# A change to a kernel

A Trainium2 kernel in Tile. Each change is traced through the code before it is run; then its result is given, and at the end why.

## The inputs

From the reference program:

~~~python
D_MODEL = 1024
BATCH = 1
SEQ = 256
DEPTH = 2
N_MIXERS = 2
N_HEADS = 16
HEAD_DIM = D_MODEL // N_HEADS
MOBA_BLOCK = 256
MOBA_TOPK = 3
Q_CHUNK = 32
ROPE_THETA = 10000.0
CONV_WIDTH = 3
D_FF = 2816
RMS_EPS = 1e-6
NEG_INF = -1e30
N_CONV_LAYERS = (DEPTH + 1) // 2
N_ATTN_LAYERS = DEPTH // 2
kernel_name = "hybrid_shortconv_moba_convffn"
_drawn_inputs = setup_inputs
def setup_inputs(seed: int = 0) -> dict:
    key = jax.random.key(seed)
    ks = jax.random.split(key, 16)
    D = D_MODEL
    f32 = jnp.float32
    def nrm(k, shape, scale):
        return jax.random.normal(k, shape, dtype=f32) * scale
    return {
        "x": nrm(ks[0], (BATCH, SEQ, D), 1.0),
        "mix_norm": 1.0 + nrm(ks[1], (DEPTH, D), 0.02),
        "sc_w_in": nrm(ks[2], (N_CONV_LAYERS, D, 3 * D), D ** -0.5),
        "sc_w_conv": nrm(ks[3], (N_CONV_LAYERS, CONV_WIDTH, D), CONV_WIDTH ** -0.5),
        "sc_w_out": nrm(ks[4], (N_CONV_LAYERS, D, D), D ** -0.5),
        "moba_w_qkv": nrm(ks[5], (N_ATTN_LAYERS, D, 3 * D), D ** -0.5),
        "moba_w_o": nrm(ks[6], (N_ATTN_LAYERS, D, D), D ** -0.5),
        "ffn_norm": 1.0 + nrm(ks[7], (DEPTH, D), 0.02),
        "ffn_w_up": nrm(ks[8], (DEPTH, D, 2 * D_FF), D ** -0.5),
        "ffn_w_conv": nrm(ks[9], (DEPTH, CONV_WIDTH, 2 * D_FF), CONV_WIDTH ** -0.5),
        "ffn_w_down": nrm(ks[10], (DEPTH, D_FF, D), D_FF ** -0.5),
        "final_norm": 1.0 + nrm(ks[11], (D,), 0.02),
    }
def setup_inputs(seed=0):
    import zlib
    import numpy as np
    out = dict(_drawn_inputs(seed))
    spreads = {}
    factors = {'ffn_norm': 3.469, 'final_norm': 2.827}
    for name, (base, spread) in spreads.items():
        noise = np.random.default_rng([zlib.crc32(name.encode()), seed]).standard_normal(out[name].shape)
        drawn = base * np.exp(spread * noise) if base else spread * noise
        out[name] = __import__('jax').numpy.asarray(drawn.astype(out[name].dtype))
    for name, factor in factors.items():
        out[name] = (out[name] * factor).astype(out[name].dtype)
    return out
~~~

## The kernel

This version passes the check below. Lines that stand in the diff are not repeated here, as marked.

~~~python
from contextlib import ExitStack
import numpy as np
import concourse.bass as bass
import concourse.tile as tile
from concourse import mybir
from concourse._compat import with_exitstack
F32 = mybir.dt.float32
F32R = mybir.dt.float32r
AF = mybir.ActivationFunctionType
ALU = mybir.AluOpType
P = 128
D = 1024
T = 256
DFF = 2816
NH = 16
HD = 64
ND = D // P
NF = DFF // P
# ... lines 19 to 34 stand in the diff
    for layer in range(2):
        if layer == 1:
            plan += [("v", h, c) for h in range(2) for c in range(4)]
            for p in range(ND):
                plan += [("q", p), ("k", p)]
            plan += [("o", p) for p in range(ND)]
        for j in range(NF):
            plan += [("up", layer, 0, j), ("up", layer, 1, j)]
            if j >= LAG_FFN:
                plan.append(("down", layer, j - LAG_FFN))
        plan += [("down", layer, j) for j in range(NF - LAG_FFN, NF)]
    return plan
# ... lines 47 to 130 stand in the diff
            S.activation(xh, xslice(m), AF.Copy, scale=gain(i, m))
            V.scalar_tensor_tensor(
# ... lines 133 to 150 stand in the diff
            E.matmul(ps[:, 0, :], ones, nm.acc[:, h, :], start=h == 0, stop=h == 1)
        if cols:
            for t in range(2):
                for h in range(2):
                    E.matmul(
                        ps[:, 1, t : t + 1],
                        nm.acc[:, h, t * P : (t + 1) * P],
                        ones[:, 0:1],
                        start=False,
                        stop=h == 1,
                        skip_group_check=True,
                    )
        n = T + 2 if cols else T
        rms = ap_.tile([P, T + 2], F32, name=f"rms{i}", tag="rms", bufs=1)
        ss = ps.rearrange("p a t -> p (a t)")[:, :n]
        mean = ap_.tile([P, T + 2], F32, name=f"mean{i}", tag="mean", bufs=1)
        V.tensor_scalar(mean[:, :n], ss, 1.0 / D, EPS, op0=ALU.mult, op1=ALU.add)
        S.activation(rms[:, :n], mean[:, :n], AF.Sqrt)
        nm.r = ap_.tile([P, T + 2], F32, name=f"rstd{i}", tag="rstd", bufs=2)
        V.reciprocal(nm.r[:, :n], rms[:, :n])
# ... lines 171 to 199 stand in the diff
        def add(self, key, a, first, last, ms=range(ND)):
            wh, wl = unit(key)
            for m in ms:
                s = slice(m * P, (m + 1) * P)
                passes(
                    self.b[m // 2][:, m % 2, :],
                    (wh[:, s], wl[:, s]),
                    a,
# ... lines 208 to 293 stand in the diff
            wh, wl = unit(("v", half, c))
            for k2 in range(2):
                k = 2 * c + k2
                s = slice(k2 * 512, (k2 + 1) * 512)
                for t in range(2):
                    ts_ = slice(t * P, (t + 1) * P)
                    dst = vps[t].rearrange("p a t -> p (a t)")
                    kw = {"skip_group_check": True}
# ... lines 302 to 417 stand in the diff
            )
        (nc.sync if pair % 2 else nc.scalar).dma_start(out[:, 2 * pair : 2 * pair + 2, :], o)
def shape_constants():
    half = HD // 2
    inv = np.float32(10000.0) ** (-np.arange(half, dtype=np.float32) / np.float32(half))
    ang = np.arange(T, dtype=np.float32)[:, None] * inv.astype(np.float32)[None, :]
    cos, sin = np.cos(ang).T, np.sin(ang).T
    c4 = np.concatenate([cos] * 4, 0)
    s4 = np.concatenate([-sin, -sin, sin, sin], 0)
    scale = np.float32(HD**-0.5)
    ropes = np.stack([c4 * scale, s4 * scale, c4, s4], 1).astype(np.float32)
    masks = np.zeros((P, P + T + 2), np.float32)
    masks[:, :P] = np.eye(P)
    row, col = np.arange(P)[:, None], np.arange(P)[None, :]
    masks[:, 2 * P : 3 * P] = np.where(col <= row, 0.0, NEG)
    for h in range(2):
        masks[:, P + T + h] = (np.arange(P) // 32) % 2 == h
    return ropes, masks
def kernel(**inputs):
    import concourse.bacc as bacc
    from concourse.bass_utils import run_bass_kernel_spmd
    a = {k: np.asarray(v) for k, v in inputs.items()}
    def columns(w, c):
        return w[:, c].reshape(ND, P, len(c)).transpose(1, 0, 2)
    def head_columns(base, p):
        h = base + 2 * p * HD + np.arange(2 * HD).reshape(2, 2, HD // 2)
# ... lines 444 to 449 stand in the diff
            return a["sc_w_out"][0][key[2] * P : (key[2] + 1) * P]
        if kind == "up":
            return columns(a["ffn_w_up"][key[1]], key[2] * DFF + key[3] * P + np.arange(P))
        if kind == "down":
            return a["ffn_w_down"][key[1]][key[2] * P : (key[2] + 1) * P]
        if kind == "v":
            w = a["moba_w_qkv"][0][:, 2 * D + key[1] * 512 : 2 * D + (key[1] + 1) * 512]
            return w.reshape(ND, P, 512)[2 * key[2] : 2 * key[2] + 2].transpose(1, 0, 2)
# ... lines 458 to 481 stand in the diff
    }
    arrays = {k: np.ascontiguousarray(v) for k, v in arrays.items()}
    nc = bacc.Bacc("TRN2", target_bir_lowering=False, num_devices=1)
    args = [
        nc.dram_tensor(n, v.shape, mybir.dt.from_np(v.dtype), kind="ExternalInput").ap()
        for n, v in arrays.items()
    ]
    args.append(nc.dram_tensor("out", (P, ND, T), F32, kind="ExternalOutput").ap())
    with tile.TileContext(nc) as tc:
        trunk(tc, *args)
    r = run_bass_kernel_spmd(nc, [arrays], core_ids=[0])
    got = np.asarray(r.results[0]["out"])
    return np.ascontiguousarray(got.transpose(2, 1, 0).reshape(1, T, D))
~~~

## The check

Each version is built for the chip and then run in the instruction-level simulator with its race detector on. The run must end, and the outputs must be finite and agree with the reference within bounds. A version can fail by a data race, a semaphore race, a deadlock, NaN or inf, wrong values, a read of memory that it has not written, or a refusal by the build. The simulator fills memory that was never written with NaN and refuses most reads of bytes that still belong to an earlier tile. Tile gives a tile its slot at its first write; tiles of one tag take their slots in the order in which the code first writes them, while other ready work may be reordered; a deadlock over slots is found when the kernel is built. The race detector takes semaphore waits and drains, with what follows from them, as order. Queue order serves between TensorE's matmuls and transposes, except in the row-tile case below; on another engine it does not order a compute instruction's write after an earlier compute instruction's read, whatever the distance. It also counts as data races, when nothing orders them, two engines on one PSUM bank and 32-partition quadrant, reads included; two matmuls from different row tiles of one tiling mode into one bank and quadrant; and two Pool instructions in which different Q7 cores both read or both write the same 16 partitions, the cores being counted from each operand's start partition. A wait on an engine's compute instruction covers its earlier compute instructions. Most reads of SBUF or PSUM bytes last written under another tensor's name are refused, padding included.

## Change 1, to the kernel above

~~~diff
--- before.py
+++ after.py
@@ -19,16 +19,21 @@
 EPS = 1e-6
 NEG = -1e30
 U = 1024
+U0 = 3 * 2 * P
 LAG_MIX = 2
-LAG_FFN = 3
-CHUNK = 2
+LAG_FFN = 4
 NG = 5
+LOADS = 5
+SPLITS = 5
+AHEAD = 3
 NBIG = 10
-NT = 8
+NT = 10
+NPS = 7
 def weight_plan():
-    plan = []
+    plan = [("first", q) for q in range(4)]
     for j in range(ND):
-        plan += [("in", 0, 1, j), ("in", 0, 2, j), ("in", 0, 0, j)]
+        if j:
+            plan += [("in", 0, 1, j), ("in", 0, 2, j), ("in", 0, 0, j)]
         if j >= LAG_MIX:
             plan.append(("out", 0, j - LAG_MIX))
     plan += [("out", 0, j) for j in range(ND - LAG_MIX, ND)]
@@ -47,84 +52,109 @@
 PLAN = weight_plan()
 INDEX = {k: i for i, k in enumerate(PLAN)}
 NU = len(PLAN)
-CHUNKS = [(0, 1), (1, 1), (2, 1), (3, 1)]
-while CHUNKS[-1][0] + CHUNKS[-1][1] < NU:
-    _s = CHUNKS[-1][0] + CHUNKS[-1][1]
-    CHUNKS.append((_s, min(CHUNK, NU - _s)))
-CHUNK_OF = {}
-for _c, (_s, _n) in enumerate(CHUNKS):
-    for _i in range(_n):
-        CHUNK_OF[_s + _i] = (_c, _i)
+WIDTH = [U0 if k[0] == "first" else U for k in PLAN]
+CHUNKS = [[0], [1], [2], [3], [4]]
+while CHUNKS[-1][-1] + 1 < NU:
+    _s = CHUNKS[-1][-1] + 1
+    CHUNKS.append(list(range(_s, min(_s + 2, NU))))
+CHUNK_OF = {u: (c, sum(WIDTH[v] for v in us if v < u)) for c, us in enumerate(CHUNKS) for u in us}
+CHUNK_WIDTH = [sum(WIDTH[u] for u in us) for us in CHUNKS]
+CHUNK_START = [P * sum(CHUNK_WIDTH[:c]) for c in range(len(CHUNKS))]
+class InOrder:
+    def __init__(self, tc, engine):
+        self.tc, self.engine, self.last = tc, engine, None
+    def __getattr__(self, name):
+        f = getattr(self.engine, name)
+        def call(*args, **kw):
+            r = f(*args, **kw)
+            if self.last is not None:
+                self.tc.add_manual_dep(
+                    r.ins,
+                    self.last.name,
+                    mybir.DependencyInfo(
+                        mybir.DependencyClass.NoSync, mybir.DependencyReason.DATA
+                    ),
+                    reason="issue order",
+                )
+            self.last = r.ins
+            return r
+        return call
 @with_exitstack
-def trunk(ctx: ExitStack, tc: tile.TileContext, x, wall, small, ropes, masks, out):
+def trunk(ctx: ExitStack, tc: tile.TileContext, x, wall, gains, small, ropes, masks, out):
     nc = tc.nc
-    V, S, G, E = nc.vector, nc.scalar, nc.gpsimd, nc.tensor
+    V, S, G, E = (InOrder(tc, e) for e in (nc.vector, nc.scalar, nc.gpsimd, nc.tensor))
     cp = ctx.enter_context(tc.tile_pool(name="cp", bufs=1))
-    wp = ctx.enter_context(tc.tile_pool(name="wp", bufs=3))
+    wp = ctx.enter_context(tc.tile_pool(name="wp", bufs=LOADS))
     ap_ = ctx.enter_context(tc.tile_pool(name="act", bufs=2))
     pp = ctx.enter_context(tc.tile_pool(name="pp", bufs=4, space=bass.MemoryType.PSUM))
     xt = [cp.tile([P, 2, T], F32, name=f"xt{i}") for i in range(4)]
-    sm = cp.tile([P, NG * ND + 3 * ND + 2 * 3 * 2 * NF], F32, name="sm")
+    gn_c = cp.tile([P, NG * ND], F32, name="gn_c")
+    sm = cp.tile([P, 3 * ND + 2 * 3 * 2 * NF], F32, name="sm")
     rope_c = cp.tile([P, 4, T], F32, name="rope_c")
     mk = cp.tile([P, P + T + 2], F32, name="mk")
     ones = cp.tile([P, P], F32, name="ones")
     def gain(i, m):
-        return sm[:, i * ND + m : i * ND + m + 1]
+        return gn_c[:, i * ND + m : i * ND + m + 1]
     def mix_tap(t, j):
-        o = NG * ND + t * ND + j
+        o = t * ND + j
         return sm[:, o : o + 1]
     def ffn_tap(layer, t, half, j):
-        o = NG * ND + 3 * ND + ((layer * 3 + t) * 2 + half) * NF + j
+        o = 3 * ND + ((layer * 3 + t) * 2 + half) * NF + j
         return sm[:, o : o + 1]
     state = {"dma": 0, "split": 0}
     raw, hi, lo = {}, {}, {}
-    def load_chunk(c):
-        s, n = CHUNKS[c]
-        raw[c] = wp.tile([P, n * U], F32, name=f"raw{c}", tag="raw", bufs=5)
-        nc.sync.dma_start(
-            raw[c], wall[s * P * U : (s + n) * P * U].rearrange("(p f) -> p f", p=P)
-        )
-    def split_chunk(c):
-        n = CHUNKS[c][1]
-        hi[c] = wp.tile([P, n * U], F32R, name=f"hi{c}", tag="hi")
-        lo[c] = wp.tile([P, n * U], F32R, name=f"lo{c}", tag="lo")
-        S.activation(hi[c], raw[c], AF.Copy)
-        V.tensor_sub(lo[c], raw[c], hi[c].bitcast(F32))
-    def ahead(u, loads, splits):
-        c = CHUNK_OF[min(u, NU - 1)][0]
-        while state["dma"] < min(len(CHUNKS), c + loads + 1):
-            load_chunk(state["dma"])
-            state["dma"] += 1
-        while state["split"] < min(len(CHUNKS), c + splits + 1):
-            split_chunk(state["split"])
-            state["split"] += 1
+    def load_chunk():
+        c = state["dma"]
+        state["dma"] += 1
+        w = CHUNK_WIDTH[c]
+        raw[c] = wp.tile([P, w], F32, name=f"raw{c}", tag="raw", bufs=LOADS)
+        s = CHUNK_START[c]
+        nc.sync.dma_start(raw[c], wall[s : s + P * w].rearrange("(p f) -> p f", p=P))
+    def split_next():
+        u = state["split"]
+        if u >= NU:
+            return
+        state["split"] += 1
+        c, o = CHUNK_OF[u]
+        while state["dma"] <= min(c + LOADS - 1, len(CHUNKS) - 1):
+            load_chunk()
+        w = WIDTH[u]
+        src = raw[c][:, o : o + w]
+        hi[u] = wp.tile([P, w], F32R, name=f"hi{u}", tag="hi", bufs=SPLITS)
+        lo[u] = wp.tile([P, w], F32R, name=f"lo{u}", tag="lo", bufs=SPLITS)
+        S.activation(hi[u], src, AF.Copy)
+        V.tensor_sub(lo[u], src, hi[u].bitcast(F32))
     def unit(key):
         u = INDEX[key]
-        ahead(u, 4, 1)
-        c, i = CHUNK_OF[u]
-        return hi[c][:, i * U : (i + 1) * U], lo[c][:, i * U : (i + 1) * U]
-    state["dma"] = 1
-    nc.scalar.dma_start(sm, small)
-    for i in range(4):
-        nc.scalar.dma_start(xt[i], x[:, 2 * i : 2 * i + 2, :])
-        if i == 0:
-            load_chunk(0)
-    nc.gpsimd.dma_start(rope_c, ropes)
-    nc.gpsimd.dma_start(mk, masks)
-    ident = mk[:, 0:P]
-    causal1 = mk[:, P : P + T]
-    causal0 = causal1[:, P:T]
-    hmask = [mk[:, P + T + h : P + T + h + 1] for h in range(2)]
-    V.memset(ones, 1.0)
+        while state["split"] <= u:
+            split_next()
+        return hi[u], lo[u]
+    tasks = []
+    def spawn(*gens):
+        tasks.extend(gens)
+    def slot(splits=1):
+        for _ in range(splits):
+            split_next()
+        for g in list(tasks):
+            if next(g, StopIteration) is StopIteration:
+                tasks.remove(g)
     def bank(name, tag="b"):
         return pp.tile([P, 2, T], F32, name=name, tag=tag, bufs=4)
     class Norm:
-        pass
+        def __init__(self):
+            self.xh, self.xl, self.acc = [None] * ND, [None] * ND, None
     def xslice(m):
         return xt[m // 2][:, m % 2, :]
-    def prep(i, pair, nm):
-        if not hasattr(nm, "xh"):
-            nm.xh, nm.xl, nm.acc = [None] * ND, [None] * ND, None
+    def square(i, pair, nm):
+        sq = ap_.tile([P, 2, T], F32, name=f"sq{i}_{pair}", tag="big", bufs=NBIG)
+        S.activation(sq, xt[pair], AF.Square)
+        if pair == 0:
+            nm.acc = sq
+        else:
+            acc = ap_.tile([P, 2, T], F32, name=f"acc{i}_{pair}", tag="big", bufs=NBIG)
+            G.tensor_add(acc, nm.acc, sq)
+            nm.acc = acc
+    def scaled(i, pair, nm):
         for m in (2 * pair, 2 * pair + 1):
             xh = ap_.tile([P, T], F32R, name=f"xh{i}_{m}", tag=f"xh{m}", bufs=1)
             xl = ap_.tile([P, T], F32R, name=f"xl{i}_{m}", tag=f"xl{m}", bufs=1)
@@ -133,18 +163,12 @@
                 xl, xslice(m), gain(i, m), xh.bitcast(F32), op0=ALU.mult, op1=ALU.subtract
             )
             nm.xh[m], nm.xl[m] = xh, xl
+    def prep(i, pair, nm):
+        scaled(i, pair, nm)
         square(i, pair, nm)
-    def square(i, pair, nm):
-        if pair == 0:
-            nm.acc = None
-        sq = ap_.tile([P, 2, T], F32, name=f"sq{i}_{pair}", tag="big", bufs=NBIG)
-        S.activation(sq, xt[pair], AF.Square)
-        if pair == 0:
-            nm.acc = sq
-        else:
-            acc = ap_.tile([P, 2, T], F32, name=f"acc{i}_{pair}", tag="big", bufs=NBIG)
-            G.tensor_add(acc, nm.acc, sq)
-            nm.acc = acc
+    def sqrt_table():
+        t = ap_.tile([P, 1], F32, name="warm", tag="warm", bufs=1)
+        S.activation(t, ones[:, 0:1], AF.Sqrt)
     def finish_norm(i, nm, squared=False, cols=False):
         ps = bank(f"ss{i}")
         for h in range(2):
@@ -171,29 +195,20 @@
         if squared:
             nm.r2 = ap_.tile([P, T], F32, name=f"rstd2{i}", tag="rstd2", bufs=1)
             V.tensor_mul(nm.r2, nm.r[:, :T], nm.r[:, :T])
-    def passes(dst, w, a, start, stop, last=True):
+    def passes(dst, w, a, start, stop):
         wh, wl = w
         ah, al = a
         kw = {"skip_group_check": True}
         E.matmul(dst, wh, ah, start=start, stop=False, **kw)
         E.matmul(dst, wh, al, start=False, stop=False, **kw)
         E.matmul(dst, wl, ah, start=False, stop=stop, **kw)
-    def project(dsts, keys, nm, together=1):
-        ws = [unit(k) for k in keys]
-        cuts = [(0, 6), (6, 8)] if together > 1 else [(0, 8)]
-        for n, group in enumerate([range(len(dsts))] if together > 1 else [[d] for d in range(len(dsts))]):
-            for a, b in cuts:
-                for d in group:
-                    wh, wl = ws[d]
-                    for k in range(a, b):
-                        s = slice(k * P, (k + 1) * P)
-                        passes(
-                            dsts[d],
-                            (wh[:, s], wl[:, s]),
-                            (nm.xh[k], nm.xl[k]),
-                            start=k == 0 and d == 0,
-                            stop=k == 7,
-                        )
+    def project(dst, w, nm, ks=range(ND), start=True):
+        wh, wl = w
+        for k in ks:
+            s = slice(k * P, (k + 1) * P)
+            passes(
+                dst, (wh[:, s], wl[:, s]), (nm.xh[k], nm.xl[k]), start=start and k == 0, stop=k == ND - 1
+            )
     class Accum:
         def __init__(self, name):
             self.b = [bank(f"{name}{i}", tag="a") for i in range(4)]
@@ -208,86 +223,180 @@
                     start=first and m % 2 == 0,
                     stop=last,
                 )
-    def residual(acc, pair):
-        V.tensor_add(xt[pair], xt[pair], acc.b[pair])
+        def finish(self, keys, parts, then):
+            for pair in range(4):
+                for m in (2 * pair, 2 * pair + 1):
+                    for n, (key, a) in enumerate(zip(keys, parts)):
+                        self.add(key, a, False, n == len(keys) - 1, [m])
+                V.tensor_add(xt[pair], xt[pair], self.b[pair])
+                then(pair)
+                if pair % 2:
+                    slot()
+    def split_act(h, l, v):
+        S.activation(h, v, AF.Copy)
+        V.tensor_sub(l, v, h.bitcast(F32))
+    def half_tile(name):
+        return ap_.tile([P, T], F32, name=name, tag="t", bufs=NT)
+    def pair_tile(name):
+        return ap_.tile([P, 2, T], F32, name=name, tag="big", bufs=NBIG)
+    def split_tiles(name):
+        return tuple(
+            ap_.tile([P, T], F32R, name=name + c, tag="ps" + c, bufs=NPS) for c in "hl"
+        )
     def taps(y, src, w):
         S.activation(y, src, AF.Copy, scale=w(2))
         V.scalar_tensor_tensor(y[:, 1:], src[:, : T - 1], w(1), y[:, 1:], op0=ALU.mult, op1=ALU.add)
         V.scalar_tensor_tensor(y[:, 2:], src[:, : T - 2], w(0), y[:, 2:], op0=ALU.mult, op1=ALU.add)
-    def split_act(v, name, tag, bufs):
-        h = ap_.tile([P, T], F32R, name=name + "h", tag=tag + "h", bufs=bufs)
-        l = ap_.tile([P, T], F32R, name=name + "l", tag=tag + "l", bufs=bufs)
-        S.activation(h, v, AF.Copy)
-        V.tensor_sub(l, v, h.bitcast(F32))
-        return h, l
+    nc.scalar.dma_start(gn_c, gains)
+    for i in range(4):
+        nc.scalar.dma_start(xt[i], x[:, 2 * i : 2 * i + 2, :])
+        load_chunk()
+    nc.gpsimd.dma_start(sm, small)
+    nc.gpsimd.dma_start(rope_c, ropes)
+    nc.gpsimd.dma_start(mk, masks)
+    ident = mk[:, 0:P]
+    causal1 = mk[:, P : P + T]
+    causal0 = causal1[:, P:T]
+    hmask = [mk[:, P + T + h : P + T + h + 1] for h in range(2)]
+    V.memset(ones, 1.0)
+    sqrt_table()
     nm = Norm()
-    for pair in range(4):
-        prep(0, pair, nm)
     acc, ys = Accum("mo"), {}
-    for j in range(ND):
-        cv_ps = bank(f"cv{j}")
-        b_ps = bank(f"b{j}")
-        project([cv_ps[:, 0, :], cv_ps[:, 1, :]], [("in", 0, 1, j), ("in", 0, 2, j)], nm)
-        project([b_ps[:, 0, :]], [("in", 0, 0, j)], nm)
-        if j == 0:
-            finish_norm(0, nm, squared=True)
-        cn = ap_.tile([P, T], F32, name=f"cn{j}", tag="t", bufs=NT)
-        cv = ap_.tile([P, T], F32, name=f"cvs{j}", tag="t", bufs=NT)
-        y = ap_.tile([P, T], F32, name=f"y{j}", tag="t", bufs=NT)
-        V.tensor_mul(cn, cv_ps[:, 0, :], nm.r2)
+    def mix_cv(j, cv_ps, out_y):
+        cn, cv, y = (half_tile(f"{n}{j}") for n in ("cn", "cv", "y"))
+        V.tensor_mul(cn, cv_ps[:, 0, :], nm0.r2)
+        yield
         V.tensor_mul(cv, cv_ps[:, 1, :], cn)
+        yield
         taps(y, cv, lambda t: mix_tap(t, j))
-        G.tensor_mul(y, y, nm.r[:, :T])
-        yb = ap_.tile([P, T], F32, name=f"yb{j}", tag="t", bufs=NT)
-        V.tensor_mul(yb, b_ps[:, 0, :], y)
-        ys[j] = split_act(yb, f"ys{j}", "ps", LAG_FFN + 2)
+        G.tensor_mul(y, y, nm0.r[:, :T])
+        out_y.append(y)
+    def mix_b(j, b_ps, in_y):
+        yield
+        yb = half_tile(f"yb{j}")
+        V.tensor_mul(yb, b_ps[:, 0, :], in_y[0])
+        yield
+        ys[j] = split_tiles(f"ys{j}")
+        split_act(*ys[j], yb)
+    nm0 = nm
+    cv_ps, b_ps = bank("cv0"), bank("b0")
+    dsts = (cv_ps[:, 0, :], cv_ps[:, 1, :], b_ps[:, 0, :])
+    for q in range(4):
+        scaled(0, q, nm)
+        wh, wl = unit(("first", q))
+        for k2 in range(2):
+            for i, dst in enumerate(dsts):
+                s = slice((2 * i + k2) * P, (2 * i + k2 + 1) * P)
+                k = 2 * q + k2
+                passes(
+                    dst, (wh[:, s], wl[:, s]), (nm.xh[k], nm.xl[k]), start=k == 0 and i != 1, stop=k == 7
+                )
+    for q in range(4):
+        split_next()
+        square(0, q, nm)
+    finish_norm(0, nm, squared=True)
+    box = []
+    spawn(mix_cv(0, cv_ps, box))
+    slot()
+    spawn(mix_b(0, b_ps, box))
+    for j in range(1, ND):
+        cv_ps, b_ps, box = bank(f"cv{j}"), bank(f"b{j}"), []
+        project(cv_ps[:, 0, :], unit(("in", 0, 1, j)), nm)
+        spawn(mix_cv(j, cv_ps, box))
+        slot()
+        project(cv_ps[:, 1, :], unit(("in", 0, 2, j)), nm, start=False)
+        slot()
+        project(b_ps[:, 0, :], unit(("in", 0, 0, j)), nm)
+        spawn(mix_b(j, b_ps, box))
+        slot()
         if j >= LAG_MIX:
             acc.add(("out", 0, j - LAG_MIX), ys[j - LAG_MIX], j == LAG_MIX, False)
+            slot()
+    while tasks:
+        slot(0)
     nm = Norm()
-    for pair in range(4):
-        for m in (2 * pair, 2 * pair + 1):
-            for j in range(ND - LAG_MIX, ND):
-                acc.add(("out", 0, j), ys[j], False, j == ND - 1, [m])
-        residual(acc, pair)
-        prep(1, pair, nm)
+    acc.finish(
+        [("out", 0, j) for j in (ND - 2, ND - 1)],
+        [ys[j] for j in (ND - 2, ND - 1)],
+        lambda pair: prep(1, pair, nm),
+    )
     def ffn(layer, nm, i, then):
         acc, ps = Accum(f"fo{layer}"), {}
+        gus = {}
+        def half(j, h, gn, y):
+            V.tensor_mul(gn[:, h, :], gus[j][:, h, :], nm.r[:, :T])
+            yield
+            taps(y[:, h, :], gn[:, h, :], lambda t: ffn_tap(layer, t, h, j))
+        def whole(j):
+            gn, y = pair_tile(f"gn{layer}_{j}"), pair_tile(f"gy{layer}_{j}")
+            s, p = half_tile(f"s{layer}_{j}"), half_tile(f"p{layer}_{j}")
+            a = half(j, 0, gn, y)
+            next(a)
+            yield
+            next(a, None)
+            b = half(j, 1, gn, y)
+            next(b)
+            yield
+            S.activation(s, y[:, 0, :], AF.Silu)
+            next(b, None)
+            yield
+            V.tensor_mul(p, s, y[:, 1, :])
+            yield
+            ps[j] = split_tiles(f"ps{layer}_{j}")
+            split_act(*ps[j], p)
         for j in range(NF):
-            gu = bank(f"gu{layer}_{j}")
-            project(
-                [gu[:, 0, :], gu[:, 1, :]],
-                [("up", layer, 0, j), ("up", layer, 1, j)],
-                nm,
-                together=2 if j == 0 else 1,
-            )
+            gu = gus[j] = bank(f"gu{layer}_{j}")
+            wg, wu = unit(("up", layer, 0, j)), unit(("up", layer, 1, j))
             if j == 0:
+                for ks in ((0, 1), (2, 3), (4, 5), (6, 7)):
+                    project(gu[:, 0, :], wg, nm, ks)
+                    project(gu[:, 1, :], wu, nm, ks, start=False)
+                slot()
                 finish_norm(i, nm)
-            gn = ap_.tile([P, 2, T], F32, name=f"gn{layer}_{j}", tag="big", bufs=NBIG)
-            y = ap_.tile([P, 2, T], F32, name=f"gy{layer}_{j}", tag="big", bufs=NBIG)
-            V.tensor_mul(gn, gu, nm.r[:, None, :T].to_broadcast([P, 2, T]))
-            taps(y[:, 0, :], gn[:, 0, :], lambda t: ffn_tap(layer, t, 0, j))
-            taps(y[:, 1, :], gn[:, 1, :], lambda t: ffn_tap(layer, t, 1, j))
-            s = ap_.tile([P, T], F32, name=f"s{layer}_{j}", tag="t", bufs=NT)
-            S.activation(s, y[:, 0, :], AF.Silu)
-            p = ap_.tile([P, T], F32, name=f"p{layer}_{j}", tag="t", bufs=NT)
-            V.tensor_mul(p, s, y[:, 1, :])
-            ps[j] = split_act(p, f"ps{layer}_{j}", "ps", LAG_FFN + 2)
+                spawn(whole(j))
+                slot()
+            else:
+                project(gu[:, 0, :], wg, nm)
+                spawn(whole(j))
+                slot()
+                project(gu[:, 1, :], wu, nm, start=False)
+                slot()
             if j >= LAG_FFN:
                 acc.add(("down", layer, j - LAG_FFN), ps[j - LAG_FFN], j == LAG_FFN, False)
+                slot()
         for j in range(NF - LAG_FFN, NF - 2):
             acc.add(("down", layer, j), ps[j], False, False)
-        for pair in range(4):
-            for m in (2 * pair, 2 * pair + 1):
-                for j in (NF - 2, NF - 1):
-                    acc.add(("down", layer, j), ps[j], False, j == NF - 1, [m])
-            residual(acc, pair)
-            then(pair)
+            slot()
+        while tasks:
+            slot(0)
+        sqrt_table()
+        acc.finish(
+            [("down", layer, j) for j in (NF - 2, NF - 1)],
+            [ps[j] for j in (NF - 2, NF - 1)],
+            then,
+        )
     nm2 = Norm()
     ffn(0, nm, 1, lambda pair: prep(2, pair, nm2))
     nm = nm2
     vz = [cp.tile([P, NH, P], F32, name=f"vz{t}") for t in range(2)]
+    rope = cp.tile([P, 4, T], F32, name="rope")
     for t in range(2):
         G.memset(vz[t], 0.0)
+    def evac_v(half, vps):
+        for t in range(2):
+            src = vps[t].rearrange("p a t -> p (a t)").rearrange("p (h d) -> p h d", d=HD)
+            for e in range(2):
+                S.activation(
+                    vz[t][:, half * 8 + e : half * 8 + 8 : 2, e * HD : (e + 1) * HD],
+                    src[:, e::2, :],
+                    AF.Copy,
+                    scale=nm.r[:, T + t : T + t + 1],
+                )
+            yield
+    def scale_rope():
+        for i in range(4):
+            G.tensor_mul(rope[:, i, :], rope_c[:, i, :], nm.r[:, :T])
+            yield
     for half in range(2):
         vps = [bank(f"v{half}_{t}") for t in range(2)]
         for c in range(4):
@@ -302,116 +411,132 @@
                     E.matmul(dst, nm.xh[k][:, ts_], wh[:, s], start=k == 0, stop=False, **kw)
                     E.matmul(dst, nm.xl[k][:, ts_], wh[:, s], start=False, stop=False, **kw)
                     E.matmul(dst, nm.xh[k][:, ts_], wl[:, s], start=False, stop=k == 7, **kw)
-        if half == 0:
-            finish_norm(2, nm, cols=True)
-            rope = cp.tile([P, 4, T], F32, name="rope")
-            for i in range(4):
-                V.tensor_mul(rope[:, i, :], rope_c[:, i, :], nm.r[:, :T])
-        for t in range(2):
-            src = vps[t].rearrange("p a t -> p (a t)").rearrange("p (h d) -> p h d", d=HD)
-            for e in range(2):
-                S.activation(
-                    vz[t][:, half * 8 + e : half * 8 + 8 : 2, e * HD : (e + 1) * HD],
-                    src[:, e::2, :],
-                    AF.Copy,
-                    scale=nm.r[:, T + t : T + t + 1],
-                )
+            if half == 0 and c == 3:
+                finish_norm(2, nm, cols=True)
+                spawn(scale_rope())
+            if c == 3:
+                spawn(evac_v(half, vps))
+            slot()
     def rotate(dst, ps, ci, tag):
-        rot = ap_.tile([P, T], F32, name=f"rot{tag}", tag="t", bufs=NT)
+        rot, t1 = half_tile(f"rot{tag}"), half_tile(f"t1{tag}")
         S.activation(rot[0:64, :], ps[64:128, :], AF.Copy)
         S.activation(rot[64:128, :], ps[0:64, :], AF.Copy)
-        t1 = ap_.tile([P, T], F32, name=f"t1{tag}", tag="t", bufs=NT)
         V.tensor_mul(t1, ps, rope[:, ci, :])
         G.tensor_mul(rot, rot, rope[:, ci + 1, :])
+        yield
         V.tensor_add(dst, t1, rot)
-    os_ = [None] * ND
-    def qk(p):
-        ps = bank(f"qk{p}")
-        project([ps[:, 0, :], ps[:, 1, :]], [("q", p), ("k", p)], nm)
-        q = ap_.tile([P, T], F32, name=f"q{p}", tag="t", bufs=NT)
-        k = ap_.tile([P, T], F32, name=f"k{p}", tag="t", bufs=NT)
-        rotate(q, ps[:, 0, :], 0, f"q{p}")
-        rotate(k, ps[:, 1, :], 2, f"k{p}")
-        kz = ap_.tile([P, 2, T], F32, name=f"kz{p}", tag="big", bufs=NBIG)
+    os_, qs, kzs, prs = {}, {}, {}, {}
+    def q_task(p, ps):
+        qs[p] = half_tile(f"q{p}")
+        yield from rotate(qs[p], ps[:, 0, :], 0, f"q{p}")
+    def k_task(p, ps):
+        k = half_tile(f"k{p}")
+        yield from rotate(k, ps[:, 1, :], 2, f"k{p}")
+        kz = kzs[p] = pair_tile(f"kz{p}")
         for h in range(2):
             S.activation(kz[:, h, :], k, AF.Copy, scale=hmask[h])
-        return q, kz
-    def scores(p, q, kz):
-        s0 = bank(f"s0_{p}", tag="a")
-        s1 = bank(f"s1_{p}", tag="a")
+    def scores(p):
+        q, kz = qs.pop(p), kzs.pop(p)
+        s0 = bank(f"s0_{p}", tag="a" if p < ND - 1 else "b")
+        s1 = bank(f"s1_{p}", tag="a" if p < ND - 1 else "b")
         E.matmul(s0[:, :, :P], q[:, 0:P], kz[:, :, :P], start=True, stop=True)
         E.matmul(s1, q[:, P:T], kz, start=True, stop=True)
-        mx = ap_.tile([P, 4], F32, name=f"mx{p}", tag="mx")
-        sm0 = ap_.tile([P, 2, T], F32, name=f"sm0_{p}", tag="big", bufs=NBIG)
-        sm1 = ap_.tile([P, 2, T], F32, name=f"sm1_{p}", tag="big", bufs=NBIG)
-        for h in range(2):
-            for t, (src, dst, msk, n) in enumerate(((s0, sm0, causal0, P), (s1, sm1, causal1, T))):
-                V.tensor_tensor_reduce(
-                    dst[:, h, :n], src[:, h, :n], msk, op0=ALU.add, op1=ALU.max, scale=1.0,
-                    scalar=-3.0e38, accum_out=mx[:, 2 * h + t : 2 * h + t + 1],
-                )
-        nmx = ap_.tile([P, 4], F32, name=f"nmx{p}", tag="nmx")
+        spawn(softmax(p, s0, s1))
+    def softmax(p, s0, s1):
+        sm0, sm1 = pair_tile(f"sm0_{p}"), pair_tile(f"sm1_{p}")
+        mx, nmx, sums, inv = (
+            ap_.tile([P, 4], F32, name=f"{n}{p}", tag=n) for n in ("mx", "nmx", "sums", "inv")
+        )
+        parts = [
+            (2 * h + t, src[:, h, :n], dst[:, h, :n], msk)
+            for h in range(2)
+            for t, (src, dst, msk, n) in enumerate(((s0, sm0, causal0, P), (s1, sm1, causal1, T)))
+        ]
+        for c, src, dst, msk in parts:
+            V.tensor_tensor_reduce(
+                dst, src, msk, op0=ALU.add, op1=ALU.max, scale=1.0, scalar=-3.0e38,
+                accum_out=mx[:, c : c + 1],
+            )
         V.tensor_scalar(nmx, mx, -1.0, None, op0=ALU.mult)
-        sums = ap_.tile([P, 4], F32, name=f"sums{p}", tag="sums")
-        for h in range(2):
-            for t, (dst, n) in enumerate(((sm0, P), (sm1, T))):
-                c = 2 * h + t
-                S.activation(
-                    dst[:, h, :n], dst[:, h, :n], AF.Exp, bias=nmx[:, c : c + 1],
-                    accum_out=sums[:, c : c + 1],
-                )
-        inv = ap_.tile([P, 4], F32, name=f"inv{p}", tag="inv")
+        yield
+        for c, _, dst, _ in parts:
+            S.activation(dst, dst, AF.Exp, bias=nmx[:, c : c + 1], accum_out=sums[:, c : c + 1])
+        yield
         V.reciprocal(inv, sums)
-        for h in range(2):
-            for t, (dst, n) in enumerate(((sm0, P), (sm1, T))):
-                c = 2 * h + t
-                V.tensor_scalar(dst[:, h, :n], dst[:, h, :n], inv[:, c : c + 1], None, op0=ALU.mult)
-        return sm0, sm1
-    def attend(p, sm0, sm1):
+        for c, _, dst, _ in parts:
+            V.tensor_scalar(dst, dst, inv[:, c : c + 1], None, op0=ALU.mult)
+        prs[p] = (sm0, sm1)
+    def attend(p):
+        sm0, sm1 = prs.pop(p)
         pts = []
         for h in range(2):
-            pt = bank(f"pt{p}_{h}", tag="a").rearrange("p a t -> p (a t)")
+            pt = bank(f"pt{p}_{h}", tag="a" if p < ND - 2 else "b").rearrange("p a t -> p (a t)")
             E.transpose(pt[:, 0:P], sm0[:, h, 0:P], ident)
             E.transpose(pt[:, P:T], sm1[:, h, 0:P], ident)
             E.transpose(pt[:, T : T + P], sm1[:, h, P:T], ident)
-            pt_sb = ap_.tile([P, 2, T], F32, name=f"ptsb{p}_{h}", tag="big", bufs=NBIG).rearrange("p a t -> p (a t)")[:, : T + P]
+            sb = pair_tile(f"ptsb{p}_{h}").rearrange("p a t -> p (a t)")[:, : T + P]
             if h == 0:
-                S.activation(pt_sb, pt[:, : T + P], AF.Copy)
+                S.activation(sb, pt[:, : T + P], AF.Copy)
             else:
-                V.tensor_copy(pt_sb, pt[:, : T + P])
-            pts.append(pt_sb)
+                V.tensor_copy(sb, pt[:, : T + P])
+            pts.append(sb)
+        return pts
+    def values(p, pts):
         o = bank(f"o{p}")
+        kw = {"skip_group_check": True}
         for h in range(2):
-            E.matmul(o[:, 0, :], vz[0][:, 2 * p + h, :], pts[h][:, 0:T], start=h == 0, stop=False, skip_group_check=True)
-            E.matmul(o[:, 0, P:T], vz[1][:, 2 * p + h, :], pts[h][:, T : T + P], start=False, stop=h == 1, skip_group_check=True)
-        oh = ap_.tile([P, T], F32R, name=f"oh{p}", tag=f"oh{p}", bufs=1)
-        ol = ap_.tile([P, T], F32R, name=f"ol{p}", tag=f"ol{p}", bufs=1)
-        S.activation(oh, o[:, 0, :], AF.Copy)
-        V.tensor_sub(ol, o[:, 0, :], oh.bitcast(F32))
-        os_[p] = (oh, ol)
-    qks, prs = {}, {}
-    for p in range(ND + 2):
-        if p < ND:
-            qks[p] = qk(p)
-        if 0 <= p - 1 < ND:
-            prs[p - 1] = scores(p - 1, *qks.pop(p - 1))
-        if 0 <= p - 2 < ND:
-            attend(p - 2, *prs.pop(p - 2))
+            v0, v1 = vz[0][:, 2 * p + h, :], vz[1][:, 2 * p + h, :]
+            E.matmul(o[:, 0, :], v0, pts[h][:, 0:T], start=h == 0, stop=False, **kw)
+            E.matmul(o[:, 0, P:T], v1, pts[h][:, T : T + P], start=False, stop=h == 1, **kw)
+        os_[p] = tuple(
+            ap_.tile([P, T], F32R, name=f"o{c}{p}", tag=f"o{c}{p}", bufs=1) for c in "hl"
+        )
+        split_act(*os_[p], o[:, 0, :])
+    pts = {}
+    def ready(queue):
+        return [min(queue)] if queue else []
+    for p in range(ND):
+        ps = bank(f"qk{p}")
+        project(ps[:, 0, :], unit(("q", p)), nm)
+        spawn(q_task(p, ps))
+        slot()
+        for i in ready(kzs):
+            scores(i)
+        for i in ready(pts):
+            values(i, pts.pop(i))
+        project(ps[:, 1, :], unit(("k", p)), nm, start=False)
+        spawn(k_task(p, ps))
+        slot()
+        for i in ready(prs):
+            pts[i] = attend(i)
+    slot(0)
+    for i in ready(kzs):
+        scores(i)
     acc = Accum("ao")
     for p in range(ND - 2):
+        for i in ready(pts):
+            values(i, pts.pop(i))
+        for i in ready(prs):
+            pts[i] = attend(i)
         acc.add(("o", p), os_[p], p == 0, False)
+        slot()
+    while len(os_) < ND:
+        slot(0)
+        for i in ready(prs):
+            pts[i] = attend(i)
+        for i in ready(pts):
+            values(i, pts.pop(i))
     nm = Norm()
-    for pair in range(4):
-        for m in (2 * pair, 2 * pair + 1):
-            for p in (ND - 2, ND - 1):
-                acc.add(("o", p), os_[p], False, p == ND - 1, [m])
-        residual(acc, pair)
-        prep(3, pair, nm)
+    acc.finish(
+        [("o", p) for p in (ND - 2, ND - 1)],
+        [os_[p] for p in (ND - 2, ND - 1)],
+        lambda pair: prep(3, pair, nm),
+    )
     nmf = Norm()
     ffn(1, nm, 3, lambda pair: square(4, pair, nmf))
     finish_norm(4, nmf)
     for pair in range(4):
-        o = ap_.tile([P, 2, T], F32, name=f"of{pair}", tag="big", bufs=NBIG)
+        o = pair_tile(f"of{pair}")
         for m in (2 * pair, 2 * pair + 1):
             V.scalar_tensor_tensor(
                 o[:, m % 2, :], xslice(m), gain(4, m), nmf.r[:, :T], op0=ALU.mult, op1=ALU.mult
@@ -444,6 +569,9 @@
         return h.transpose(1, 0, 2).reshape(-1)
     def weight(key):
         kind = key[0]
+        if kind == "first":
+            w = a["sc_w_in"][0].reshape(4, 2, P, 3, ND, P)[key[1], :, :, :, 0, :]
+            return w[:, :, [1, 2, 0]].transpose(1, 2, 0, 3)
         if kind == "in":
             return columns(a["sc_w_in"][0], key[2] * D + key[3] * P + np.arange(P))
         if kind == "out":
@@ -458,24 +586,21 @@
         if kind in "qk":
             return columns(a["moba_w_qkv"][0], head_columns(D * "qk".index(kind), key[1]))
         return a["moba_w_o"][0][key[1] * P : (key[1] + 1) * P]
-    units = [np.ascontiguousarray(weight(k)).reshape(P, U) for k in PLAN]
+    units = [np.ascontiguousarray(weight(k)).reshape(P, -1) for k in PLAN]
     wall = np.concatenate(
-        [np.concatenate(units[s : s + n], 1).reshape(-1) for s, n in CHUNKS]
+        [np.concatenate([units[u] for u in us], 1).reshape(-1) for us in CHUNKS]
     )
-    g = np.stack(
+    gains = np.stack(
         [a["mix_norm"][0], a["ffn_norm"][0], a["mix_norm"][1], a["ffn_norm"][1], a["final_norm"]]
     )
     small = np.concatenate(
-        [
-            g.reshape(NG * ND, P),
-            a["sc_w_conv"][0].reshape(3 * ND, P),
-            a["ffn_w_conv"].reshape(2 * 3 * 2 * NF, P),
-        ]
+        [a["sc_w_conv"][0].reshape(3 * ND, P), a["ffn_w_conv"].reshape(2 * 3 * 2 * NF, P)]
     ).T
     ropes, masks = shape_constants()
     arrays = {
         "x": a["x"][0].T.reshape(ND, P, T).transpose(1, 0, 2),
         "wall": wall,
+        "gains": gains.reshape(NG * ND, P).T,
         "small": small,
         "ropes": ropes,
         "masks": masks,
~~~

### Trace

1. Hunks in order.
 - Constants: `LAG_FFN` 4, `NT` 10, `NPS` 7, `LOADS`/`SPLITS` 5. The plan starts with four "first" units of 768 columns.
 - Chunk tables gain widths and offsets. `InOrder` chains each engine by NoSync edges. `gn_c` leaves `sm`.
 - `split_next` writes `hi`/`lo` per unit. `slot` runs generator tasks.
 - `square` and `scaled` are separate; `sqrt_table` writes `warm`.
 - `project` takes one half bank; `finish` ends an accumulator.
 - The mixer, FFN, V evacuation, rotation and softmax become tasks, attend and values plain functions, on tags b, a, t, big and psh/psl.
 - The host packs "first", `gains` and `small`.

2. Host packing. `reshape(4, 2, P, 3, ND, P)[q, :, :, :, 0, :]` gives [k2, p, part, c]. The order [1,2,0] and `transpose(1, 2, 0, 3)` give column (2i+k2)*128+c, exactly the slice in the q loop, with row q*256+k2*128+p, so k = 2q+k2. Parts 1, 2, 0 match `dsts`. `gain` reads i*8+m of 40 columns, and `sm` holds 24+264 columns with taps from 0 and 24. `CHUNK_START` is P times the prior widths, as the flattened concatenation lays them out. The indices agree.

3. PSUM flags. At k=0 the `cv0` group i=0 starts and clears the bank's bits, then i=1 with start False overwrites clear columns 256-511; `b0` starts by itself. Later, `project(cv_ps[:, 1, :], ..., start=False)` comes after V has read half 0 of the same bank. Does the late half add to stale data? No: the Trainium skill (PSUM page) says only TensorE changes the bits, and the half-0 start cleared the whole bank; half-0 matmuls set only their own columns. Tile serialises V's read against E on that bank. The FFN and qk banks follow the same pattern.

4. Raw slots. Splitting in chunk c loads through c+4, whose slot is that of c-1. Units of c-1 were split earlier in code. The first load beyond five is chunk 5, emitted at unit 1, after unit 0's split. Closed.

5. hi/lo slots, five each. With C units fully used, a split stays behind emitted readers while the split count is at most C+5. After the q loop C=4; four splits give 8, and the slot after `finish_norm` gives 9. Mixer j=1: 10, 11, 12 at C=5, 6, 7. Each unit has one slot, so at the end of j=7 C=31 and splits=36.

6. `finish` for out6, out7 (units 31, 32): the slot after pair 1 splits unit 36 into the slot of `hi[31]`, which pairs 2 and 3 still read later in code. Is that a cycle? S waits for these matmuls, and V waits at `lo[36]`. The matmuls read `hi`/`lo` 31 and 32, `ys[6]`, `ys[7]` and banks mo2, mo3, all written before. They need nothing from S or V after the split, and `unit` splits nothing further. E runs on, the slot is released, S resumes: a stall, no cycle. Pair 3 brings splits to 38 at C=33.

7. FFN 0. j=0: two projections then two slots, 40 at C=35. After j=21: C=95, splits=100; downs 18, 19 give 102 at 97. `finish` repeats step 6 with unit 102 on `hi[97]`; `ps[20]` and `ps[21]` are already made. V units end at C=107, 112; q/k at 123, 128; six o units at 129, 134, then `finish` again. The second FFN follows the same count and `u >= NU` stops it at 197.

8. Mixer tasks. Slot A of j=1: `mix_cv(0)` second step, `mix_b(0)` first. Slot B: `mix_cv(0)` appends `y` and, being earlier in the list, precedes `mix_b(0)` reading `in_y[0]`. Slot C makes `ys[0]`, before the add at j=2. Middle j=4: b at C, yb at D, `ys[4]` at A of j=5, used at j=6. `ys[7]` comes in the drain. Bank `b1` reuses `ss0`, read in `finish_norm`; `cv2` reuses `cv0`, whose last read is in slot A of j=1.

9. FFN tasks. `whole(j)` needs five steps. For j=0 they end at A of j=2. For j=20: A, B, D, A21, B21. For j=21: A, B, D and the two slots after downs 18 and 19. `ps[j-4]` always exists. About four ps pairs live against 7; gn and y need about four of ten big slots. `nm.r` is set before the first spawn.

10. V and rope. `scale_rope` writes its four parts in the slots from half 0 c=3 to half 1 c=2, before q0 rotates. `evac_v(0)` reads `v0_0` before `qk0` takes it; `v1_1` takes `ss2`. `evac_v(1)` reads `v1_1` in slot A of p=0, and `qk3` takes it at p=3.

11. Attention. `kzs[p]` appears at slot A of p+1, scores(p) next, softmax steps at B, A, B; attend(p) at p+2, values(p) at p+3. Tag a: `pt0_0` reuses `s0_0`, read at B of p=1; `s0_2` reuses `s0_1`, read at B of p=2. `ao0` reuses `s0_6`, read at B of p=7. Tag b tail: `s0_7` takes o3, `s1_7` qk6, o5 o4, `pt6_0` qk7, `pt6_1` o5; o6 takes s0_7, whose reader ran in the slot of the o-loop's p=0. Every release lies earlier in code. values(5), (6), (7) fall at o-loop p=0, 2, 4, and `os_[5]` is made before its use.

12. t in attention: q(p) is read five tiles later, against ten slots. big: `sm0(p)` is read by attend within nine tiles, against ten slots. The two-deep mx, nmx, sums and inv end inside two softmaxes.

13. SBUF: constants about 36.2 KB, weights 40,960+40,960, activations about 83 KB; near 201,000 bytes of about 208 KiB, so over 11 KiB stay free.

14. Operands: new G operations (`rope`) touch SBUF only, from partition 0. `warm` is written from `ones` and never read. PSUM is evacuated by S and V. The `InOrder` edges point backward in code. Might a NoSync edge replace a needed same-engine wait, such as `nmx` after the reduces? The printed lines only add an edge by `add_manual_dep`; Tile records data dependencies itself, and nothing printed removes one. The repeated names `warm` and `cv{j}` are not refused by any shown line.

15. The riskiest new access is the write of `hi[36]` over `hi[31]` with readers later in code; the lines of `finish`, whose pair 2 and 3 matmuls need only earlier results, close it. No fault follows from the steps. What remains uncertain is the builder's treatment of the manual edges. The forecast is that the version passes.

Verdict before the run: it passes the check (chance of passing: 80 in 100).

### Result

The version passed the check.

## Why change 1 passed

A near version deadlocked:

~~~text
DeadlockException: Deadlock detected!
Tile raw71_4822 (needed by I-4823, InstDMACopy from kernel.py::112) is waiting for a slot of tag 'raw' of pool 'wp' (bufs=5); all of that tag's slots are held by raw66_4235, raw67_4358, raw68_4481, raw69_4604, raw70_4727.
Tile hi128_4769 (needed by I-4771, InstActivation from kernel.py::69) is waiting for a slot of tag 'hi' of pool 'wp' (bufs=5); all of that tag's slots are held by hi123_4483, hi124_4548, hi125_4606, hi126_4671, hi127_4729.
If the tiles on a line above must be live at the same time, raise bufs= for their tag or give some of them another tag.
  line 615, in kernel: with tile.TileContext(nc) as tc:
~~~

From that version to this one:

~~~diff
--- before.py
+++ after.py
@@ -510,5 +510,5 @@
         for i in ready(prs):
             pts[i] = attend(i)
-    slot()
+    slot(0)
     for i in ready(kzs):
         scores(i)
~~~

The place that could break is the `slot(0)` after the q/k loop. `InOrder` fixes S and E to code order, and `hi` has `SPLITS` = 5 slots, so splitting a unit needs the matmuls reading the unit five earlier. After the q/k loop, 123 units are used and 128 split. `hi123` to `hi127` hold all slots, and the readers of unit 123, `("o", 0)`, come only in the `o` loop.

`slot(0)` splits nothing but still advances the tasks. The k task therefore makes `kz7`, `scores(7)` can run, and unit 128 is split only after `("o", 0)` is added.

With `slot()`, the `hi128` activation comes first on S. It waits for the `("o", 0)` matmuls, which stand behind `scores(7)` on E. Those scores need `kz7`, which stands behind `hi128` on S.

The message names `hi128` waiting on `hi123` to `hi127`. `raw71` follows from this: `raw66` holds units 127 and 128 and stays held by the stuck split. The rule comes from the code and the message.

The early split in `finish` is harmless, because its remaining matmuls need nothing later on S or V.

On a chip. No chip run of this version is shown, and a pass in the simulator leaves that open.

The trace in hindsight. The forecast was right. Steps 5 and 7 decided it: at most C+5 splits, and 128 at C=123. They never quoted `slot(0)` or tested the scores standing before the `o` matmuls; step 15 chose the `finish` split instead.

Step 9 is false: "For j=0 they end at A of j=2". The five steps fall at j=0, A and B of j=1, then A and B of j=2, so they end at B. Step 13 holds: the tiles sum to 201,164 bytes before padding, leaving about 11,600 of about 212,800, over 11 KiB.

Step 14 rested on a guess about the builder's handling of manual edges and repeated names. The pass settles that for the build and simulator.

To carry over. When a change fixes each engine's issue order and prefetches into a small ring, compare units split with units used at every prefetch call. Where the next slot's readers come later in code, check whether anything before them on their engine needs work queued behind the prefetch.
